# Max-unpool kernel: Tile pools and scheduling replaced by hand-placed instructions in the entry block, with explicit semaphores, uneven groups and a reused index buffer

A Trainium2 kernel in Tile, reviewed for correctness before it was run.

## The reference

~~~python
import numpy as np
def setup_inputs():
    batch, channels, h, w = 16, 64, 32, 32
    return {
        "x": np.random.randn(batch, channels, h, w).astype(np.float32),
        "indices": np.random.randint(0, 4, (batch, channels, h, w)).astype(np.int32),
        "kernel_size": 2,
    }
def reference(x: np.ndarray, indices: np.ndarray, kernel_size: int) -> np.ndarray:
    batch, channels, h, w = x.shape
    out_h, out_w = h * kernel_size, w * kernel_size
    output = np.zeros((batch, channels, out_h, out_w), dtype=np.float32)
    for b in range(batch):
        for c in range(channels):
            for i in range(h):
                for j in range(w):
                    idx = indices[b, c, i, j]
                    h_offset = idx // kernel_size
                    w_offset = idx % kernel_size
                    out_i = i * kernel_size + h_offset
                    out_j = j * kernel_size + w_offset
                    output[b, c, out_i, out_j] = x[b, c, i, j]
    return output.astype(np.float32)
import numpy as _np_drawn
_drawn = setup_inputs
def setup_inputs():
    _np_drawn.random.seed(121551394)
    return _drawn()
~~~

## The kernel before

This version passed the check below.

~~~python
from contextlib import ExitStack
import concourse.bass as bass
import concourse.tile as tile
from concourse import bass_utils, mybir
from concourse._compat import with_exitstack
P = 128
@with_exitstack
def kernel_body(
    ctx: ExitStack,
    tc: tile.TileContext,
    x: bass.AP,
    indices: bass.AP,
    kernel_size: bass.AP,
    out: bass.AP,
):
    nc = tc.nc
    assert kernel_size == 2
    B, C, H, W = x.shape
    n_img = B * C
    T = n_img // P
    assert T * P == n_img and C % T == 0
    NG = 4
    G = T // NG
    x_v = x.rearrange("b (ch g t) h w -> g (b ch) (t h w)", g=NG, t=G)
    idx_v = indices.rearrange("b (ch g t) h w -> g (b ch) (t h w)", g=NG, t=G)
    idx_v32 = idx_v.bitcast(mybir.dt.int32)
    out_v = out.rearrange("b (ch g t) oh ow -> g (b ch) (t oh ow)", g=NG, t=G)
    ld = ctx.enter_context(tc.tile_pool(name="ld", bufs=NG))
    st = ctx.enter_context(tc.tile_pool(name="st", bufs=3))
    xs, idxs = [], []
    for g in range(NG):
        x_t = ld.tile([P, G * H * W], mybir.dt.float32, tag="x")
        nc.sync.dma_start(out=x_t[:], in_=x_v[g])
        idx_t = ld.tile([P, 2 * G * H * W], mybir.dt.int32, tag="idx")
        nc.scalar.dma_start(out=idx_t[:], in_=idx_v32[g])
        xs.append(x_t.rearrange("p (t i j) -> p t i j", t=G, j=W))
        idxs.append(
            idx_t.rearrange("p (t i j two) -> p t i j two", t=G, j=W, two=2)[
                :, :, :, :, 0
            ]
        )
    for g in range(NG):
        out_t = st.tile([P, G * 4 * H * W], mybir.dt.float32)
        o_c = out_t.rearrange(
            "p (m i two j wo) -> p m i two j wo", m=G, two=2, wo=2, j=W
        )
        for pidx in range(4):
            nc.vector.scalar_tensor_tensor(
                out=o_c[:, :, :, pidx // 2, :, pidx % 2],
                in0=idxs[g],
                scalar=pidx,
                in1=xs[g],
                op0=mybir.AluOpType.is_equal,
                op1=mybir.AluOpType.mult,
            )
        nc.sync.dma_start(out=out_v[g], in_=out_t[:])
_INS = ['x', 'indices', 'kernel_size']
_OUTS = [((16, 64, 64, 64), 'float32')]
_NUMBERS = {'kernel_size': 2}
def kernel(**inputs):
    import numpy as _np
    import concourse.bacc as _bacc
    import concourse.tile as _tile
    from concourse import mybir as _mybir
    from concourse.bass_utils import run_bass_kernel_spmd as _run
    nc = _bacc.Bacc("TRN2", target_bir_lowering=False, num_devices=1)
    arrays, args = {}, []
    for name in _INS:
        if name in _NUMBERS:
            args.append(_NUMBERS[name])
            continue
        a = _np.ascontiguousarray(inputs[name])
        if a.dtype.kind in "iu":
            a = a.astype(_np.int64)
        arrays[f"in_{name}_dram"] = a
        args.append(nc.dram_tensor(f"in_{name}_dram", a.shape, _mybir.dt.from_np(a.dtype), kind="ExternalInput").ap())
    for i, (shape, dtype) in enumerate(_OUTS):
        dt = _mybir.dt.from_np(_np.dtype(dtype))
        args.append(nc.dram_tensor(f"out_{i}_dram", shape, dt, kind="ExternalOutput").ap())
    with _tile.TileContext(nc) as tc:
        kernel_body(tc, *args)
    r = _run(nc, [arrays], core_ids=[0])
    got = tuple(r.results[0][f"out_{i}_dram"] for i in range(len(_OUTS)))
    return got[0]
~~~

## The change

The rewrite takes the unpool kernel out of Tile's scheduler and writes its instructions straight into the entry block, with the three input loads placed ahead of the start-up barrier so that they start at once. Work is split into five groups of 1, 1, 2, 2 and 2 images per partition, so the first store can leave early. Each group is four `scalar_tensor_tensor` passes on the Vector engine and one store from the Sync queue, ordered by the semaphores `x_in`, `idx_in`, `made` and `stored`. The last group's output reuses the first index buffer, and every semaphore is brought back to zero before the program ends.

~~~diff
--- before.py
+++ after.py
@@ -3,8 +3,41 @@
 import concourse.tile as tile
 from concourse import bass_utils, mybir
 from concourse._compat import with_exitstack
 P = 128
+F32 = mybir.dt.float32
+I32 = mybir.dt.int32
+class Program:
+    def __init__(self, nc):
+        self.nc = nc
+        self.block = nc.main_func.blocks[0]
+        self.kernel_block = nc.cur_bb.bb.name
+    def __enter__(self):
+        ins = self.block.instructions
+        self.branches = [i for i in ins if "Branch" in type(i).__name__]
+        n = len(ins) - len(self.branches)
+        assert all("Branch" in type(ins[k]).__name__ for k in range(n, len(ins)))
+        del ins[n:]
+        self.nc.switch_bb(self.block.name, parent=None)
+        self.symbolic = self.nc._always_lower_symbolic_ap
+        self.nc._always_lower_symbolic_ap = False
+        return self
+    def first(self, made):
+        ins = self.block.instructions
+        assert ins[len(ins) - 1].name == made.ins.name
+        moved = ins.pop()
+        at = next(
+            k
+            for k, i in enumerate(ins)
+            if i.engine == moved.engine and isinstance(i, mybir.InstDrain)
+        )
+        ins.insert(at, moved)
+    def __exit__(self, kind, *_):
+        self.nc._always_lower_symbolic_ap = self.symbolic
+        if kind is None:
+            for b in self.branches:
+                self.block.instructions.append(b)
+            self.nc.switch_bb(self.kernel_block, parent=None)
 @with_exitstack
 def kernel_body(
     ctx: ExitStack,
     tc: tile.TileContext,
@@ -18,43 +51,70 @@
     B, C, H, W = x.shape
     n_img = B * C
     T = n_img // P
     assert T * P == n_img and C % T == 0
-    NG = 4
-    G = T // NG
-    x_v = x.rearrange("b (ch g t) h w -> g (b ch) (t h w)", g=NG, t=G)
-    idx_v = indices.rearrange("b (ch g t) h w -> g (b ch) (t h w)", g=NG, t=G)
-    idx_v32 = idx_v.bitcast(mybir.dt.int32)
-    out_v = out.rearrange("b (ch g t) oh ow -> g (b ch) (t oh ow)", g=NG, t=G)
-    ld = ctx.enter_context(tc.tile_pool(name="ld", bufs=NG))
-    st = ctx.enter_context(tc.tile_pool(name="st", bufs=3))
-    xs, idxs = [], []
-    for g in range(NG):
-        x_t = ld.tile([P, G * H * W], mybir.dt.float32, tag="x")
-        nc.sync.dma_start(out=x_t[:], in_=x_v[g])
-        idx_t = ld.tile([P, 2 * G * H * W], mybir.dt.int32, tag="idx")
-        nc.scalar.dma_start(out=idx_t[:], in_=idx_v32[g])
-        xs.append(x_t.rearrange("p (t i j) -> p t i j", t=G, j=W))
-        idxs.append(
-            idx_t.rearrange("p (t i j two) -> p t i j two", t=G, j=W, two=2)[
-                :, :, :, :, 0
-            ]
-        )
-    for g in range(NG):
-        out_t = st.tile([P, G * 4 * H * W], mybir.dt.float32)
-        o_c = out_t.rearrange(
-            "p (m i two j wo) -> p m i two j wo", m=G, two=2, wo=2, j=W
-        )
-        for pidx in range(4):
-            nc.vector.scalar_tensor_tensor(
-                out=o_c[:, :, :, pidx // 2, :, pidx % 2],
-                in0=idxs[g],
-                scalar=pidx,
-                in1=xs[g],
-                op0=mybir.AluOpType.is_equal,
-                op1=mybir.AluOpType.mult,
+    GROUPS = [(0, 1), (1, 1), (2, 2), (4, 2), (6, 2)]
+    NG = len(GROUPS)
+    HALF = T // 2
+    N = H * W
+    x_v = x.rearrange("b (ch t) h w -> (b ch) (t h w)", t=T)
+    idx_v = indices.rearrange("b (ch g t) h w -> g (b ch) (t h w)", g=2, t=HALF)
+    idx_v32 = idx_v.bitcast(I32)
+    out_v = out.rearrange("b (ch t) oh ow -> (b ch) (t oh ow)", t=T)
+    x_t = nc.alloc_sbuf_tensor("x_t", [P, T * N], F32).ap()
+    idx_t = [
+        nc.alloc_sbuf_tensor(f"idx_t{g}", [P, 2 * HALF * N], I32).ap()
+        for g in range(2)
+    ]
+    out_t = [
+        nc.alloc_sbuf_tensor(f"out_t{at}", [P, n * 4 * N], F32).ap()
+        for at, n in GROUPS[:-1]
+    ]
+    out_t.append(idx_t[0].bitcast(F32))
+    x_in = nc.alloc_semaphore("x_in")
+    idx_in = [nc.alloc_semaphore(f"idx_in{g}") for g in range(2)]
+    made = nc.alloc_semaphore("made")
+    stored = nc.alloc_semaphore("stored")
+    x_c = x_t.rearrange("p (t i j) -> p t i j", t=T, j=W)
+    idx_c = [
+        t.rearrange("p (t i j two) -> p t i j two", t=HALF, j=W, two=2)[:, :, :, :, 0]
+        for t in idx_t
+    ]
+    with Program(nc) as program:
+        program.first(nc.sync.dma_start(out=x_t, in_=x_v).then_inc(x_in, 16))
+        for g in range(2):
+            program.first(
+                nc.scalar.dma_start(out=idx_t[g], in_=idx_v32[g]).then_inc(
+                    idx_in[g], 16
+                )
             )
-        nc.sync.dma_start(out=out_v[g], in_=out_t[:])
+        nc.vector.wait_ge(x_in, 16).then_inc(x_in, -16)
+        for g, (at, n) in enumerate(GROUPS):
+            half, k = at // HALF, at % HALF
+            if k == 0:
+                nc.vector.wait_ge(idx_in[half], 16).then_inc(idx_in[half], -16)
+            if g == NG - 1:
+                nc.vector.wait_ge(made, sum(a < HALF for a, _ in GROUPS))
+            o_c = out_t[g].rearrange(
+                "p (m i two j wo) -> p m i two j wo", m=n, two=2, wo=2, j=W
+            )
+            for pidx in range(4):
+                op = nc.vector.scalar_tensor_tensor(
+                    out=o_c[:, :, :, pidx // 2, :, pidx % 2],
+                    in0=idx_c[half][:, k : k + n],
+                    scalar=pidx,
+                    in1=x_c[:, at : at + n],
+                    op0=mybir.AluOpType.is_equal,
+                    op1=mybir.AluOpType.mult,
+                )
+            op.then_inc(made, 1)
+        for g, (at, n) in enumerate(GROUPS):
+            nc.sync.wait_ge(made, g + 1)
+            nc.sync.dma_start(
+                out=out_v[:, at * 4 * N : (at + n) * 4 * N], in_=out_t[g]
+            ).then_inc(stored, 16)
+        nc.sync.sem_inc(made, -NG)
+        nc.sync.wait_ge(stored, 16 * NG).then_inc(stored, -16 * NG)
 _INS = ['x', 'indices', 'kernel_size']
 _OUTS = [((16, 64, 64, 64), 'float32')]
 _NUMBERS = {'kernel_size': 2}
 def kernel(**inputs):
~~~

## The check

The check is the build for the chip, then a run in the instruction-level simulator with its race detector on. The run must end, and the outputs must be finite and agree with the reference within bounds. The ways it can end:

A. it passes
B. a data race: two accesses to the same memory (SBUF, PSUM or DRAM) that nothing orders, a PSUM bank conflict among them
C. a semaphore race: a wait that different increments can meet, or an increment or clear that is not ordered with a wait and can change what the wait sees
D. deadlock or hang: instructions wait on each other for ever, whether the build finds the cycle, the simulator stops, or the run times out
E. NaN or inf turns up in an output or on the way
F. wrong values: finite, but they differ from the reference by more than the check allows
G. a read of memory that was never written or still holds another tile's data, or an access out of bounds
H. the build refuses the kernel: no space, an operand or instruction that the hardware rules do not allow, or a check of the builder such as low-precision accumulation
I. the chip stops the program with an error

## The review, before the run

**SBUF space.** With T = 8 and N = 1024, `x_t` takes 32 KiB per partition and the two `idx_t` buffers take 64 KiB. The four allocated `out_t` buffers take 16 + 16 + 32 + 32 = 96 KiB. The total is 192 KiB, the same as the old pools (4 × 24 + 3 × 32). The Trainium skill page "SBUF — State Buffer" gives about 208 KiB usable.

**Layouts.** `x_v` and `out_v` use channel = ch·8 + t. `idx_v` uses ch·8 + g·4 + t. `half, k = at // HALF, at % HALF` gives (0,0), (0,1), (0,2), (1,0), (1,2), so index and data slices match. The groups cover t = 0..7 once. Each operand has at most three free dimensions, as before. The aliased output, `idx_t[0].bitcast(F32)`, is [128, 8192], which is exactly n·4·N for n = 2.

**Loads to compute.** `x_in`, `idx_in[0]` and `idx_in[1]` each have one DMA adding 16 and one Vector wait for 16. Groups 0 and 3 are the ones with `k == 0`, so each index half is waited for before its first read. Each `.then_inc(..., -16)` sits on the only wait for that semaphore, after the only increment is complete. No other wait can be confused.

**Compute to store.** `op.then_inc(made, 1)` is on the fourth pass only. Vector runs and completes its queue in order, so `made >= g + 1` covers all four passes of group g. The four passes write disjoint elements: row parity `pidx // 2` and column parity `pidx % 2`. There is no true write-write overlap without a wait, though a detector that compared bounding ranges would object. Every output element is written, so no unwritten bytes are stored.

**Reuse of `idx_t[0]`.** It is written by the DMA, read by groups 0, 1 and 2, then written by group 4. Before group 4, Vector runs `nc.vector.wait_ge(made, sum(a < HALF for a, _ in GROUPS))`. The sum counts a = 0, 1, 2, so the wait is for 3. The increments come in order from one engine, so 3 means that group 2 has finished its reads. Group 4 reads `idx_t[1]` and x, so input and output do not overlap. The store of this buffer waits for `made >= 5`.

**Resetting `made`.** `nc.sync.sem_inc(made, -NG)` follows Sync's wait for 5. The fifth increment comes after Vector's wait for 3 in program order, so the subtraction cannot starve that wait. No wait on `made` remains after it.

**Stores.** Five DMAs add 16 each to `stored`, and the only wait is for 80. A partial count from several DMAs cannot satisfy it. The DRAM slices are disjoint.

**Deadlock.** The loads wait for nothing, Vector waits only for loads and its own earlier work, and Sync waits for Vector. There is no cycle.

**Numerics.** Indices 0..3 compare exactly in fp32, and the mask times finite x is exact up to the sign of zero. Only the low int32 word of each int64 is used, as in the old kernel.

**Entry-block surgery.** This deserves the least trust. `Program` removes the trailing branches, switches blocks inside a `TileContext`, and `first` moves each load before that engine's first `InstDrain`. The two Scalar loads keep their order, since each is inserted directly before the drain. The branches are re-appended, so Tile's closing block still follows. The asserts check the branch tail and that the moved instruction is the newest. What the code does not show is whether start-up clears semaphores before its barrier, which would race with the early DMA increments. It also does not show whether the instruction list is live, or whether the builder accepts negative increments. The explicit return of every semaphore to zero suggests a design that relies on zero at entry rather than on a start-up clear.

Chances: A 0.74, B 0.06, C 0.06, D 0.03, E 0.005, F 0.02, G 0.015, H 0.06, I 0.01.

Forecast: A

## The result

The version passed the check.

## An earlier try

An earlier version of this change failed with a data race:

~~~text
RaceCondition: Single-core race (core 0)
WRITE(idx_t0) without proper synchronization with prior op READ(idx_t0) which is DVE instruction #4, but this WRITE is only synchronized with DVE instructions through #0.
Prior Instruction I-63 : DVE TensorScalarPtr out=[dt.float32@out_t0_set+65:[[4096, 128], [128, 32], [2, 32]]] in=[dt.int32@idx_t0_set:[[8192, 128], [2, 1024]], 3, dt.float32@x_t_set:[[8192, 128], [1, 1024]]] op0=AluOpType.is_equal reverse0=False op1=AluOpType.mult reverse1=False apply_transpose=False is_tensor_scalar_addr=False is_scalar_tensor_tensor=True is_tensor_tensor_scan=False negate_second_output=False  update:S[made]++1
Current Instruction I-77 : DVE TensorScalarPtr out=[dt.float32@idx_t0_set:[[8192, 128], [128, 64], [2, 32]]] in=[dt.int32@idx_t1_set+4096:[[8192, 128], [2, 2048]], 0, dt.float32@x_t_set+6144:[[8192, 128], [1, 2048]]] op0=AluOpType.is_equal reverse0=False op1=AluOpType.mult reverse1=False apply_transpose=False is_tensor_scalar_addr=False is_scalar_tensor_tensor=True is_tensor_tensor_scan=False negate_second_output=False 
~~~

From that version to this one:

~~~diff
--- before.py
+++ after.py
@@ -92,6 +92,8 @@
             half, k = at // HALF, at % HALF
             if k == 0:
                 nc.vector.wait_ge(idx_in[half], 16).then_inc(idx_in[half], -16)
+            if g == NG - 1:
+                nc.vector.wait_ge(made, sum(a < HALF for a, _ in GROUPS))
             o_c = out_t[g].rearrange(
                 "p (m i two j wo) -> p m i two j wo", m=n, two=2, wo=2, j=W
             )
~~~

## Which parts matter

Each of these was run through the same check:

- the change without its part at lines 22 to 56 (from `NG = 4`) of the kernel before: passed the check

## Why

**Reuse of `idx_t[0]`.** This is the place the runs decide. The last output buffer is `out_t.append(idx_t[0].bitcast(F32))`, so group 4 overwrites the index words that groups 0, 1 and 2 read. All of these accesses are on the Vector engine.

The earlier try had everything except the extra wait before the last group, and the race detector refused it. The current instruction in that report reads `idx_t1_set+4096` and `x_t_set+6144`. With k = 2 the index offset is 2·2·1024 = 4096, and with at = 6 the x offset is 6·1024 = 6144. Its scalar is 0, so it is the first pass of group 4. The prior instruction has scalar 3, writes `out_t0_set+65` and carries `S[made]++1`, so it is the last pass of group 0.

Program order on one engine was not accepted as an order between that read and that write: "only synchronized with DVE instructions through #0". The wait for `idx_in[1]` orders Vector after a DMA. It says nothing about Vector's own earlier reads.

The fix is `nc.vector.wait_ge(made, sum(a < HALF for a, _ in GROUPS))`. HALF is 4 and the group starts are 0, 1, 2, 4, 6, so the sum is 3. Each group adds one to `made` on its fourth pass, through `op.then_inc(made, 1)`. The value 3 therefore means that group 2, the last reader of `idx_t[0]`, has finished. A wait for 2 would leave group 2's reads uncovered (not run).

**One increment for four passes.** Only the fourth pass signals, and the stores and the wait for 3 rely on it to cover the first three. The passing run shows that the detector accepts this. The four passes of a group write interleaved elements (`pidx // 2`, `pidx % 2`) with no wait between them. They are disjoint, and the detector accepted that as well.

**Returning `made` to zero.** `nc.sync.sem_inc(made, -NG)` stands after the loop whose last wait is for 5. The fifth increment is behind Vector's wait for 3 in Vector's own order, so the subtraction cannot come before that wait is met. Subtracting one after each store instead could keep `made` below 3 and hang Vector (not run).

**Loads.** Each of `x_in`, `idx_in[0]` and `idx_in[1]` has one DMA adding 16, one wait for 16, and its reset on that wait. The condition `k == 0` holds for groups 0 and 3, the first users of each index half.

**Stores.** Five DMAs add 16 each to `stored`, and the only wait is for 80, the full total. No smaller count from several DMAs in flight can satisfy it.

**Values.** The groups cover the eight images once. For n = 2 the aliased buffer holds 8192 floats, which equals n·4·N. Every output element is written by one of the four passes, so nothing unwritten is stored.

**Not settled.** The run without the part from `NG = 4` puts the old Tile body back and leaves `Program` defined but unused. Its pass shows only that the added definitions do no harm. No run takes `first` or the semaphore resets away singly, so the evidence does not say whether either is needed. That the early loads are safe in the simulator rests on the passing run alone.

## On a chip

The pass does not show that the semaphores are zero, and stay untouched, when the loads placed ahead of the start-up drain add to them on a real chip. The Trainium skill page "DMA: Bandwidth & Descriptors" asks that a DMA semaphore be 0 at its first use. The code brings all of its semaphores back to zero before it ends, but nothing shown says what start-up does on hardware.

## The review in hindsight

The forecast of A was right. The deciding step is the paragraph on `idx_t[0]`: "The sum counts a = 0, 1, 2, so the wait is for 3", followed by "3 means that group 2 has finished its reads". It names the writer, the three reading groups and the line between them. The earlier try confirms that this line decides the result, since the version without it was refused for that pair of accesses.

One gap remains. The review leans on "Vector runs and completes its queue in order" without saying where that stops being enough. The earlier try shows that the race detector does not count queue order alone as an order between a read and a later overwrite on the same engine. Saying so would have explained why the wait is needed at all.

The doubt about a detector comparing bounding ranges for the four passes did not come true. Naming the entry-block surgery as the least trusted place was fair, because no run isolates it.

## What to carry to other kernels

When a kernel leaves Tile and a buffer is reused by hand, list its last readers and find the semaphore wait (or, for compute on one engine, the wait or explicit drain) between them and the new writer, even when both are on the same engine. In the earlier try, program order on Vector and a wait on an unrelated DMA semaphore did not count. Then work out the wait value as a number and check that it covers the last reader, and that any later subtraction comes only after the wait is met.
